# Reordered ScalarE, VectorE and TensorE work in layer 0's mixing and feed-forward phases, with the last layer-0 head pair's outputs handed over in halves

A Trainium2 kernel in raw Bass, reviewed for correctness before it was run.

## The reference

~~~python
import math
import jax, jax.numpy as jnp
from jax import lax
import numpy as np
D_MODEL = 1024
BATCH = 1
SEQ = 256
DEPTH = 2
POOL_WINDOWS = (2, 4, 8, 16)
N_POOL_GROUPS = 4
POOL_GROUP_DIM = 64
POOL_WIDTH = N_POOL_GROUPS * POOL_GROUP_DIM
DIFF_HEADS = 6
DIFF_HEAD_DIM = 64
DIFF_V_DIM = 2 * DIFF_HEAD_DIM
DIFF_QK = 2 * DIFF_HEADS * DIFF_HEAD_DIM
DIFF_WIDTH = DIFF_HEADS * DIFF_V_DIM
DIFF_QBLOCK = 128
CONV_CH = 256
CONV_WIDTH = 31
MOBA_HEADS = 6
MOBA_HEAD_DIM = 128
MOBA_WIDTH = MOBA_HEADS * MOBA_HEAD_DIM
MOBA_BLOCK = 256
MOBA_TOPK = 3
MOBA_QCHUNK = 16
MIX_WIDTH = POOL_WIDTH + DIFF_WIDTH
AB_IN = POOL_WIDTH + 2 * DIFF_QK + DIFF_WIDTH
CD_IN = 2 * CONV_CH + 3 * MOBA_WIDTH
D_FF = -(-8 * D_MODEL // (3 * 256)) * 256
N_AB = (DEPTH + 1) // 2
N_CD = DEPTH // 2
EPS = 1e-6
NEG = -1e30
kernel_name = "hybrid_pool_diffattn_conformer_moba_trunk"
def rms_norm(x, g):
    x32 = x.astype(jnp.float32)
    y = x32 * lax.rsqrt(jnp.mean(jnp.square(x32), axis=-1, keepdims=True) + EPS)
    return (y * g).astype(x.dtype)
def layer_norm(x, g, b):
    x32 = x.astype(jnp.float32)
    mu = jnp.mean(x32, axis=-1, keepdims=True)
    var = jnp.mean(jnp.square(x32 - mu), axis=-1, keepdims=True)
    return ((x32 - mu) * lax.rsqrt(var + EPS) * g + b).astype(x.dtype)
def multiscale_pool(u, w_groups, scale):
    B_, S, _ = u.shape
    u32 = u.astype(jnp.float32)
    cs = jnp.cumsum(u32, axis=1)
    cs = jnp.concatenate([jnp.zeros_like(cs[:, :1]), cs], axis=1)
    pos = jnp.arange(S)
    outs = []
    for g, w in enumerate(POOL_WINDOWS):
        sl = slice(g * POOL_GROUP_DIM, (g + 1) * POOL_GROUP_DIM)
        c = cs[:, :, sl]
        upper = c[:, 1:]
        lower = jnp.pad(c, ((0, 0), (w - 1, 0), (0, 0)))[:, :S]
        cnt = jnp.minimum(pos + 1, w).astype(jnp.float32)[None, :, None]
        outs.append((upper - lower) / cnt - u32[:, :, sl])
    d = jnp.stack(outs, axis=2).astype(u.dtype)
    y = jnp.einsum('bsgc,gcd->bsgd', d, w_groups)
    return y.reshape(B_, S, POOL_WIDTH) * scale
def diff_attention(q, k, v, lam_params, subln_g, lam_init):
    B_, S = q.shape[:2]
    lp = lam_params.astype(jnp.float32)
    lam = jnp.exp(jnp.sum(lp[0] * lp[1])) - jnp.exp(jnp.sum(lp[2] * lp[3])) + lam_init
    kh = k.transpose(0, 2, 1, 3)
    vh = v.transpose(0, 2, 1, 3)
    nblk = S // DIFF_QBLOCK
    qb = q.reshape(B_, nblk, DIFF_QBLOCK, 2 * DIFF_HEADS, DIFF_HEAD_DIM).transpose(1, 0, 3, 2, 4)
    key_pos = jnp.arange(S)
    scale = DIFF_HEAD_DIM ** -0.5
    def block(args):
        q_blk, bi = args
        s = jnp.einsum('bhqd,bhkd->bhqk', q_blk, kh).astype(jnp.float32) * scale
        q_pos = bi * DIFF_QBLOCK + jnp.arange(DIFF_QBLOCK)
        s = jnp.where(key_pos[None, :] <= q_pos[:, None], s, NEG)
        p = jax.nn.softmax(s, axis=-1).reshape(B_, DIFF_HEADS, 2, DIFF_QBLOCK, S)
        a = p[:, :, 0] - lam * p[:, :, 1]
        return jnp.einsum('bhqk,bhkd->bhqd', a.astype(vh.dtype), vh)
    o = lax.map(block, (qb, jnp.arange(nblk)))
    o = rms_norm(o, subln_g) * (1.0 - lam_init)
    return o.transpose(1, 0, 3, 2, 4).reshape(B_, S, DIFF_WIDTH)
def conformer_conv(u, conv_w, conv_b, ln_g, ln_b):
    h = u[..., :CONV_CH] * jax.nn.sigmoid(u[..., CONV_CH:])
    h = lax.conv_general_dilated(
        h, conv_w[:, None, :], window_strides=(1,), padding=[(CONV_WIDTH - 1, 0)],
        dimension_numbers=('NWC', 'WIO', 'NWC'), feature_group_count=CONV_CH) + conv_b
    return jax.nn.silu(layer_norm(h, ln_g, ln_b))
def moba_attention(q, k, v):
    B_, S = q.shape[:2]
    Sp = -(-S // MOBA_BLOCK) * MOBA_BLOCK
    pad = ((0, 0), (0, Sp - S), (0, 0), (0, 0))
    q, k, v = [jnp.pad(t, pad).transpose(0, 2, 1, 3) for t in (q, k, v)]
    nb = Sp // MOBA_BLOCK
    topk = min(MOBA_TOPK, nb)
    k_blocks = k.reshape(B_, MOBA_HEADS, nb, MOBA_BLOCK, MOBA_HEAD_DIM)
    v_blocks = v.reshape(B_, MOBA_HEADS, nb, MOBA_BLOCK, MOBA_HEAD_DIM)
    k_mean = jnp.mean(k_blocks.astype(jnp.float32), axis=3).astype(k.dtype)
    nch = Sp // MOBA_QCHUNK
    qc = q.reshape(B_, MOBA_HEADS, nch, MOBA_QCHUNK, MOBA_HEAD_DIM).transpose(2, 0, 1, 3, 4)
    b_idx = jnp.arange(B_)[:, None, None, None]
    h_idx = jnp.arange(MOBA_HEADS)[None, :, None, None]
    blk_ids = jnp.arange(nb)
    own_off = jnp.arange(MOBA_BLOCK)
    scale = MOBA_HEAD_DIM ** -0.5
    def chunk(args):
        q_c, ci = args
        start = ci * MOBA_QCHUNK
        i = start // MOBA_BLOCK
        q_pos = start + jnp.arange(MOBA_QCHUNK)
        gate = jnp.einsum('bhqd,bhnd->bhqn', q_c, k_mean).astype(jnp.float32)
        gate = jnp.where(blk_ids < i, gate, NEG)
        _, idx = lax.top_k(gate, topk)
        valid = idx < i
        k_sel = k_blocks[b_idx, h_idx, idx]
        v_sel = v_blocks[b_idx, h_idx, idx]
        s_sel = jnp.einsum('bhqd,bhqjkd->bhqjk', q_c, k_sel).astype(jnp.float32) * scale
        s_sel = jnp.where(valid[..., None], s_sel, NEG).reshape(B_, MOBA_HEADS, MOBA_QCHUNK, topk * MOBA_BLOCK)
        k_own = lax.dynamic_slice_in_dim(k, i * MOBA_BLOCK, MOBA_BLOCK, axis=2)
        v_own = lax.dynamic_slice_in_dim(v, i * MOBA_BLOCK, MOBA_BLOCK, axis=2)
        s_own = jnp.einsum('bhqd,bhkd->bhqk', q_c, k_own).astype(jnp.float32) * scale
        s_own = jnp.where(i * MOBA_BLOCK + own_off[None, :] <= q_pos[:, None], s_own, NEG)
        p = jax.nn.softmax(jnp.concatenate([s_sel, s_own], axis=-1), axis=-1)
        p_sel = p[..., :topk * MOBA_BLOCK].reshape(B_, MOBA_HEADS, MOBA_QCHUNK, topk, MOBA_BLOCK).astype(v.dtype)
        p_own = p[..., topk * MOBA_BLOCK:].astype(v.dtype)
        return (jnp.einsum('bhqjk,bhqjkd->bhqd', p_sel, v_sel)
                + jnp.einsum('bhqk,bhkd->bhqd', p_own, v_own))
    o = lax.map(chunk, (qc, jnp.arange(nch)))
    return o.transpose(1, 0, 3, 2, 4).reshape(B_, Sp, MOBA_WIDTH)[:, :S]
def setup_inputs(seed: int = 0) -> dict:
    key = jax.random.key(seed)
    ks = jax.random.split(key, 20)
    f32 = jnp.float32
    def nrm(k, shape, s):
        return jax.random.normal(k, shape, f32) * s
    return {
        "x": nrm(ks[0], (BATCH, SEQ, D_MODEL), 1.0),
        "norm_mix_g": 1.0 + nrm(ks[1], (DEPTH, D_MODEL), 0.02),
        "norm_ffn_g": 1.0 + nrm(ks[2], (DEPTH, D_MODEL), 0.02),
        "norm_final_g": 1.0 + nrm(ks[3], (D_MODEL,), 0.02),
        "ab_w_in": nrm(ks[4], (N_AB, D_MODEL, AB_IN), D_MODEL ** -0.5),
        "ab_w_out": nrm(ks[5], (N_AB, MIX_WIDTH, D_MODEL), MIX_WIDTH ** -0.5),
        "pool_w": nrm(ks[6], (N_AB, N_POOL_GROUPS, POOL_GROUP_DIM, POOL_GROUP_DIM), POOL_GROUP_DIM ** -0.5),
        "pool_scale": 1.0 + nrm(ks[7], (N_AB, POOL_WIDTH), 0.02),
        "diff_lambda": nrm(ks[8], (N_AB, 4, DIFF_HEAD_DIM), 0.1),
        "diff_subln_g": 1.0 + nrm(ks[9], (N_AB, DIFF_V_DIM), 0.02),
        "cd_w_in": nrm(ks[10], (N_CD, D_MODEL, CD_IN), D_MODEL ** -0.5),
        "cd_w_out": nrm(ks[11], (N_CD, MIX_WIDTH, D_MODEL), MIX_WIDTH ** -0.5),
        "conv_w": nrm(ks[12], (N_CD, CONV_WIDTH, CONV_CH), CONV_WIDTH ** -0.5),
        "conv_b": nrm(ks[13], (N_CD, CONV_CH), 0.02),
        "conv_ln_g": 1.0 + nrm(ks[14], (N_CD, CONV_CH), 0.02),
        "conv_ln_b": nrm(ks[15], (N_CD, CONV_CH), 0.02),
        "ffn_w_gate": nrm(ks[16], (DEPTH, D_MODEL, D_FF), D_MODEL ** -0.5),
        "ffn_w_up": nrm(ks[17], (DEPTH, D_MODEL, D_FF), D_MODEL ** -0.5),
        "ffn_w_down": nrm(ks[18], (DEPTH, D_FF, D_MODEL), D_FF ** -0.5),
    }
def reference(x, norm_mix_g, norm_ffn_g, norm_final_g, ab_w_in, ab_w_out, pool_w, pool_scale,
              diff_lambda, diff_subln_g, cd_w_in, cd_w_out, conv_w, conv_b, conv_ln_g, conv_ln_b,
              ffn_w_gate, ffn_w_up, ffn_w_down):
    B_, S, _ = x.shape
    h = x
    for layer in range(DEPTH):
        xn = rms_norm(h, norm_mix_g[layer])
        j = layer // 2
        if layer % 2 == 0:
            proj = xn @ ab_w_in[j]
            o = POOL_WIDTH
            u_pool = proj[..., :o]
            q = proj[..., o:o + DIFF_QK].reshape(B_, S, 2 * DIFF_HEADS, DIFF_HEAD_DIM)
            k = proj[..., o + DIFF_QK:o + 2 * DIFF_QK].reshape(B_, S, 2 * DIFF_HEADS, DIFF_HEAD_DIM)
            v = proj[..., o + 2 * DIFF_QK:].reshape(B_, S, DIFF_HEADS, DIFF_V_DIM)
            lam_init = 0.8 - 0.6 * math.exp(-0.3 * layer)
            y_a = multiscale_pool(u_pool, pool_w[j], pool_scale[j])
            y_b = diff_attention(q, k, v, diff_lambda[j], diff_subln_g[j], lam_init)
            mix = jnp.concatenate([y_a, y_b], axis=-1) @ ab_w_out[j]
        else:
            proj = xn @ cd_w_in[j]
            o = 2 * CONV_CH
            u_conv = proj[..., :o]
            q = proj[..., o:o + MOBA_WIDTH].reshape(B_, S, MOBA_HEADS, MOBA_HEAD_DIM)
            k = proj[..., o + MOBA_WIDTH:o + 2 * MOBA_WIDTH].reshape(B_, S, MOBA_HEADS, MOBA_HEAD_DIM)
            v = proj[..., o + 2 * MOBA_WIDTH:].reshape(B_, S, MOBA_HEADS, MOBA_HEAD_DIM)
            y_c = conformer_conv(u_conv, conv_w[j], conv_b[j], conv_ln_g[j], conv_ln_b[j])
            y_d = moba_attention(q, k, v)
            mix = jnp.concatenate([y_c, y_d], axis=-1) @ cd_w_out[j]
        h = h + mix
        hn = rms_norm(h, norm_ffn_g[layer])
        h = h + (jax.nn.silu(hn @ ffn_w_gate[layer]) * (hn @ ffn_w_up[layer])) @ ffn_w_down[layer]
    return rms_norm(h, norm_final_g)
_drawn_inputs = setup_inputs
def setup_inputs(seed=0):
    import zlib
    import numpy as np
    out = dict(_drawn_inputs(seed))
    spreads = {}
    factors = {'norm_ffn_g': 3.253,
     'norm_final_g': 3.013,
     'pool_scale': 7.182,
     'diff_subln_g': 3.933,
     'conv_b': 5.781,
     'conv_ln_g': 8.0,
     'conv_ln_b': 8.0}
    for name, (base, spread) in spreads.items():
        noise = np.random.default_rng([zlib.crc32(name.encode()), seed]).standard_normal(out[name].shape)
        drawn = base * np.exp(spread * noise) if base else spread * noise
        out[name] = __import__('jax').numpy.asarray(drawn.astype(out[name].dtype))
    for name, factor in factors.items():
        out[name] = (out[name] * factor).astype(out[name].dtype)
    return out
~~~

## The kernel before

This version passed the check below.

Parts that the change does not touch are left out, as marked.

~~~python
import math
from contextlib import ExitStack
import concourse.bass as bass
from concourse import mybir
F32 = mybir.dt.float32
F32R = mybir.dt.float32r
BF16 = mybir.dt.bfloat16
ALU = mybir.AluOpType
ACT = mybir.ActivationFunctionType
AX_X = mybir.AxisListType.X
P = 128
HALVES = 2
EPS = 1e-6
NEG = -1e30
POOL_WINDOWS = (2, 4, 8, 16)
LAM_INIT = 0.8 - 0.6 * math.exp(-0.3 * 0)
IDENT_MADE = 3
MASK_MADE = IDENT_MADE + 3
CONSTS_MADE = MASK_MADE + 1 + sum(1 + (w - 1) for w in POOL_WINDOWS)
CONV_SWISHED = 5
SLAB = 2048
PARTED = 4
FIRST_SLABS = 2
FIRST_PARTS = 3
RAW_SLOTS = 3
SLOTS = 6
LOADS = 2
OUT_ROWS = ((2, 0, 4, 6), (2, 4, 6, 0))
QK_BANKS = (((0, 1), (4, 5), (4, 5)), ((4, 5),) * 3)
Q_FIRST = (0, 3)
R_BANK = 2
SCORE_BANKS = ((0, 1, 2), (0, 1, 2), (6, 4, 5))
PROB_T_BANKS = ((6, 7), (6, 2), (6, 4))
POOL_BANK = 1
OUT_BANK = (3, 7, 5)
Y_BANK = ((3, 7, 6), (3, 7, 7))
def trunk(nc, x, x_cols, norm_mix_g, norm_ffn_g, norm_final_g, params_in, slabs, out):
    SEQ, D = x.shape
    KC = D // P
    POOL = 256
    DFF = 2816
    TAPS = 31
    CONV = 256
    HEADS = 6
    HD = 128
    WIDTH = HEADS * HD
    NCH = DFF // 256
    HALFD = D // 2
    assert SEQ == 2 * P and D == 1024 and DFF % 256 == 0 and POOL == 256 and CONV == 256
    NAT = (4, 5)
# ... lines 51 to 53 left out
    SLABS = ffn0[1] + 3 * NCH
# ... lines 55 to 64 left out
    with ctx:
        def sb(name, shape, dt=F32):
            return ctx.enter_context(nc.sbuf_tensor(name, shape, dt))
        def sem(name):
            return ctx.enter_context(nc.semaphore(name))
# ... lines 70 to 107 left out
        bank = ctx.enter_context(nc.psum_tensor("bank", [P, 8, 512], F32))
# ... lines 109 to 125 left out
        UPAD = 16
# ... lines 127 to 133 left out
        PAD = TAPS - 1
# ... lines 135 to 172 left out
        k_done = sem("k_done")
        scored = sem("scored")
        map_scored = sem("map_scored")
        nmax_ready = sem("nmax_ready")
        exp_done = sem("exp_done")
        probs_ready = sem("probs_ready")
        prob_t = sem("prob_t")
        probT_a = sem("probT_a")
        probT_b = sem("probT_b")
        o_done = sem("o_done")
        o_squared = sem("o_squared")
        o_ready = sem("o_ready")
        y_t = sem("y_t")
        y_hi = sem("y_hi")
        y_lo = sem("y_lo")
        lam_exp = sem("lam_exp")
        branch_t = sem("branch_t")
        branch_act = sem("branch_act")
        branch_dve = sem("branch_dve")
        branch_lo = sem("branch_lo")
        pooled = sem("pooled")
        conv_step = sem("conv_step")
        up_done = sem("up_done")
        tanh_done = sem("tanh_done")
        gated = sem("gated")
        act_ready = sem("act_ready")
        act_t = sem("act_t")
        at_hi = sem("at_hi")
        at_lo = sem("at_lo")
        dve_chain = sem("dve_chain")
        POWS = ([("norm", 0, 0), ("norm", 0, 1)] + [("head", j, 0) for j in range(3)]
                + [("norm", st, hf) for st in (1, 2) for hf in range(2)]
                + [("ln", 0, 0)] + [("norm", st, hf) for st in (3, 4) for hf in range(2)])
        def pow_no(kind, a, b=0):
            return POWS.index((kind, a, b)) + 1
        def slot(s):
            return s % SLOTS
        def norm_no(st, half=0, b=0):
            return 4 * (st - 1) + 2 * half + b
        def part_no(s, p=0):
            return FIRST_PARTS * s + p + 1 if s < FIRST_SLABS else FIRST_SLABS * (FIRST_PARTS - 1) + s + 1
        block = ctx.enter_context(nc.Block())
        @block.sync
        def _(sp):
            def into_slot(s):
                if in_register(s) or s >= RAW_SLOTS:
                    sp.wait_ge(lo_ready, s - RAW_SLOTS + 1)
            def load(s, static_slot=None):
                t = s if static_slot is None else static_slot
                into_slot(s)
                for c in (slice(0, SLAB // 2), slice(SLAB // 2, SLAB)):
# ... lines 224 to 308 left out
        def _(act):
            A = nc.scalar.activation
            def split_hi(s, static_slot=None, turn=None):
                t = s if static_slot is None else static_slot
                act.wait_ge(raw_loaded[t % RAW_SLOTS],
# ... lines 314 to 316 left out
                if static_slot is None and s < PARTED:
                    if s >= FIRST_SLABS:
                        part_his(s)
                    c = slice(FIRST_PARTS * 512 if s < FIRST_SLABS else SLAB // 2, SLAB)
                    A(w_hi[:, s, c], raw[:, s % RAW_SLOTS, c], ACT.Copy).then_inc(hi_ready, 1)
                else:
                    A(w_hi[:, t % SLOTS, :], raw[:, t % RAW_SLOTS, :], ACT.Copy).then_inc(hi_ready, 1)
            def part_his(s, p=0):
                if s < FIRST_SLABS:
                    act.wait_ge(first_loaded[FIRST_PARTS * s + p], 16)
                c = slice(p * 512, (p + 1) * 512) if s < FIRST_SLABS else slice(0, SLAB // 2)
                A(w_hi[:, s, c], raw[:, s % RAW_SLOTS, c], ACT.Copy).then_inc(part_hi, 1)
            def cols_his(*ks):
                for k in ks:
# ... lines 331 to 348 left out
            def norm_hi(st, half, blocks=(0, 1)):
                for b in blocks:
                    act.wait_ge(normed_t, norm_no(st, half, b) + 1)
                    A(xT_hi[:, half, 4 * b:4 * b + 4, :].rearrange("p k t -> p (k t)"), bank[:, 6 + b, :],
                      ACT.Copy).then_inc(xt_hi, 1)
            def q_evac(g, sub=0):
                l, j = divmod(g, 3)
                if g == 0:
                    act.wait_ge(*((q_done, 1) if sub == 0 else (slab_used, mix0[0] + NAT[0] + 2)))
                    A(qT[:, sub, :], bank[:, Q_FIRST[sub], 0:SEQ], ACT.Copy).then_inc((q_half, q_copied)[sub], 1)
                    return
                act.wait_ge(q_done, g + 1)
                last = A(qT.rearrange("p s t -> p (s t)"), bank[:, QK_BANKS[l][j][0], :], ACT.Copy)
                if l == 1:
                    if j == 0:
                        last.then_inc(q_half, 1)
                    act.wait_ge(slab_used, mix0[l] + NAT[l] + 2 * j + 2)
                    last = A(kT.rearrange("p s t -> p (s t)"), bank[:, 5, :], ACT.Copy)
                last.then_inc(q_copied, 1)
            def exps(l, j):
# ... lines 369 to 382 left out
                last.then_inc(exp_done, 1)
            def probT_evac(l, j):
                g = 3 * l + j
                for hd in range(1 + l):
                    act.wait_ge(prob_t, 2 * g + hd + 1)
                    A(probT[:, hd, :, :].rearrange("p b q -> p (b q)"), bank[:, PROB_T_BANKS[j][hd], 0:3 * P],
                      ACT.Copy).then_inc(probT_a, 1)
            def o_squares(j):
                act.wait_ge(o_done, j + 1)
                for i in range(4):
                    last = A(o_sb[:, i // 2, i % 2, :], bank[:, OUT_BANK[j], i * P:(i + 1) * P], ACT.Square,
                             accum_out=osq[:, i:i + 1])
                last.then_inc(o_squared, 1)
            def y_hi_evac(l, j):
                act.wait_ge(y_t, 3 * l + j + 1)
                A(yT_hi[:, :, 2 + 2 * j:4 + 2 * j, :],
                  bank[:, Y_BANK[l][j], :].rearrange("p (h k t) -> p h k t", h=2, k=2), ACT.Copy).then_inc(y_hi, 1)
            def mix0_act():
                split_his(4, 5)
                for half in range(HALVES):
                    norm_squares(0, half)
                split_his(6)
                for half in range(HALVES):
                    act.wait_ge(pow_done, pow_no("norm", 0, half))
                    act.wait_ge(slab_used, 2)
                    A(v[:, half, 0:512], bank[:, 4 + half, :], ACT.Copy, scale=rstd[:, half:half + 1])\
                        .then_inc(nat_copied, 1)
                for half in range(HALVES):
                    act.wait_ge(slab_used, 4)
                    A(u_sb[:, half, :], bank[:, 6 + half, 0:POOL], ACT.Copy, scale=rstd[:, half:half + 1])
                    A(v[:, half, 512:768], bank[:, 6 + half, 256:512], ACT.Copy, scale=rstd[:, half:half + 1])\
                        .then_inc(nat_copied, 1)
                act.wait_ge(rows_t, 1)
                for i in range(2):
                    last = A(rT[:, i, :], bank[:, R_BANK, 0:SEQ], ACT.Copy)
                last.then_inc(rows_copied, 1)
                split_his(7)
                q_evac(0)
                act.wait_ge(branch_t, 1)
                act.wait_ge(consts, CONSTS_MADE)
                A(u_in[:, :, UPAD:], bank[:, 6, :].rearrange("p (c t) -> p c t", c=2), ACT.Copy).then_inc(branch_act, 1)
                split_his(8)
                q_evac(0, 1)
                act.wait_ge(lam_exp, 1)
                A(lam_t[:, 2:4], lam_t[:, 0:2], ACT.Exp).then_inc(lam_exp, 1)
                split_his(9)
                exps(0, 0)
                split_his(10, 11)
                q_evac(1)
                probT_evac(0, 0)
                o_squares(0)
                exps(0, 1)
                split_his(12, 13)
                q_evac(2)
                y_hi_evac(0, 0)
                probT_evac(0, 1)
                act.wait_ge(branch_t, 2)
                for c in range(2):
                    A(yT_hi[:, :, c, :], bank[:, POOL_BANK, c * 256:(c + 1) * 256].rearrange("p (h t) -> p h t", h=2),
                      ACT.Copy, scale=chan[:, c, TAPS + 3:TAPS + 4]).then_inc(branch_act, 1)
                o_squares(1)
                exps(0, 2)
# ... lines 445 to 451 left out
            def mix1_act():
# ... lines 453 to 456 left out
                def v_evac(half):
                    act.wait_ge(*((nat_done, 2) if half == 0 else (slab_used, m + 4)))
                    A(v[:, half, 0:512], bank[:, 5, :], ACT.Copy).then_inc(nat_copied, 1)
                def last_v_evac(half):
                    act.wait_ge(*((nat_done, 3) if half == 0 else (slab_used, m + 5)))
                    A(v[:, half, 512:768], bank[:, 4 + half, 0:256], ACT.Copy).then_inc(nat_copied, 1)
                gate_tanh(0)
                split_his(m + 4)
# ... lines 465 to 500 left out
                A(yT_hi[:, :, 0:2, :].rearrange("p h c t -> p c h t"),
                  conv_acc.rearrange("p c (h t) -> p c h t", h=2), ACT.Copy, scale=0.5).then_inc(branch_act, 1)
                split_his(f + 2)
            def last_scale(half):
# ... lines 505 to 508 left out
            def ffn_act(l):
                U = 2 * NCH * l
# ... lines 511 to 516 left out
                def at_hi_evac(n, p, ip, half):
                    act.wait_ge(act_t, U + n + 1)
                    A(actT_hi[:, half, 2 * ip:2 * ip + 2, :].rearrange("p k t -> p (k t)"),
                      bank[:, 6 + p, 0:256], ACT.Copy).then_inc(at_hi, 1)
                f = ffn0[l]
                norm_squares(2 * l + 1, 0)
# ... lines 523 to 541 left out
                    split(0)
                    tanh(i, 0, 0)
                    at_hi_evac(2 * i - 1, 1, 1 - p, 1)
                    split(1)
                    tanh(i, 1, 1)
                    at_hi_evac(2 * i, 0, p, 0)
                    split(2)
                with act.Fori(2, NCH - 1, 2) as i:
                    chunk(i, 0)
                    chunk(i + 1, 1)
                last = NCH - 1
                nxt, st = f + 3 * NCH, 2 * l + 2
                split_his(nxt - 1)
                tanh(last, 0, 0)
                at_hi_evac(2 * last - 1, 1, 1 - last % 2, 1)
                split_his(nxt)
                at_hi_evac(2 * last, 0, last % 2, 0)
                split_his(nxt + 1)
                norm_squares(st, 0)
                split_his(nxt + 2)
                tanh(last, 1, 1)
                if l == 0:
                    norm_hi(st, 0, (0,))
                at_hi_evac(2 * last + 1, 1, last % 2, 1)
                if l == 0:
                    norm_hi(st, 0, (1,))
                split_his(nxt + 3)
                if l == 1:
                    last_scale(0)
                norm_squares(st, 1)
                if l == 1:
                    last_scale(1)
            act.dma_start(first_cols, x_cols[:, 0:KC + SEQ]).then_inc(cols_loaded[0], 16)
            act.dma_start(x_rest[:, 1, :], cols_of[:, 1, :]).then_inc(cols_loaded[1], 16)
            act.wait_ge(consts, 1)
            A(lam_t[:, 0:1], power[:, 0:1], ACT.Copy)
            for s in range(FIRST_SLABS):
                for p in range(FIRST_PARTS):
# ... lines 580 to 590 left out
        def _(dve):
            V = nc.vector
            chain = [0]
            def link(ins):
                chain[0] += 1
                ins.then_inc(dve_chain, 1)
                dve.wait_ge(dve_chain, chain[0])
            def split_lo(s, static=None):
                t = s if static is None else static
                parted = static is None and s < PARTED
# ... lines 601 to 604 left out
                V.tensor_tensor(w_lo[:, t % SLOTS, c], raw[:, t % RAW_SLOTS, c],
                                w_hi[:, t % SLOTS, c].bitcast(F32), ALU.subtract).then_inc(lo_ready, 1)
            def part_los(s, p=0):
                dve.wait_ge(part_hi, part_no(s, p))
# ... lines 609 to 615 left out
            def cols_los(*ks):
                for k in ks:
                    if k == 0:
                        dve.wait_ge(cols_loaded[0], 16)
                        V.tensor_scalar(xT_hi[:, :, 0, :], x_in[0].rearrange("p (n t) -> p n t", n=HALVES), gcol[:, 0:1],
                                        None, ALU.mult).then_inc(col0_hi, 1)
                        dve.wait_ge(col0_hi, 1)
                    else:
# ... lines 624 to 627 left out
            def norm_rows():
# ... lines 629 to 638 left out
                link(V.tensor_scalar(rscale[:, :], rstd[:, 0:HALVES], float(64) ** -0.5, None, ALU.mult))
            def norm_add(st, half):
                for b in range(2):
                    if half and b:
# ... lines 643 to 654 left out
            def norm_scale(st, half):
# ... lines 656 to 669 left out
                for b in range(2):
                    c = slice(b * HALFD, (b + 1) * HALFD)
                    V.scalar_tensor_tensor(xn[:, c], h[:, half, c], rstd[:, half:half + 1], gain[:, c],
                                           ALU.mult, ALU.mult).then_inc(normed, 1)
            def norm_lo(st, half, blocks=(0, 1)):
                for b in blocks:
                    dve.wait_ge(xt_hi, norm_no(st, half, b) + 1)
                    hi = xT_hi[:, half, 4 * b:4 * b + 4, :].rearrange("p k t -> p (k t)")
                    lo = xT_lo[:, half, 4 * b:4 * b + 4, :].rearrange("p k t -> p (k t)")
                    V.tensor_tensor(lo, bank[:, 6 + b, :], hi.bitcast(F32), ALU.subtract).then_inc(xt_lo, 1)
            def k_evac(g):
                if g == 0:
# ... lines 682 to 703 left out
            def combine(j):
                for q, pq in ((0, p0), (1, p1)):
# ... lines 706 to 709 left out
                    for hd in range(2):
                        last = V.tensor_scalar(pq[:, 2 * hd, :], pq[:, 2 * hd, :],
                                               rsum[:, 4 * q + 2 * hd:4 * q + 2 * hd + 1], None, ALU.mult)
                    link(last)
                    for hd in range(2):
                        last = V.scalar_tensor_tensor(
                            pq[:, 2 * hd, :], pq[:, 2 * hd + 1, :],
                            rsum[:, 4 * q + 2 * hd + 1:4 * q + 2 * hd + 2], pq[:, 2 * hd, :], ALU.mult, ALU.add)
                last.then_inc(probs_ready, 1)
            def normalize(j):
                dve.wait_ge(exp_done, 2 * (3 + j) + 2)
                both = lambda t: t[:, :].rearrange("p (q m) -> p q m", q=2)[:, :, 0:2]
                link(V.reciprocal(both(rsum), both(sums)))
                for q, pq in ((0, p0), (1, p1)):
                    for hd in range(2):
                        last = V.tensor_scalar(pq[:, hd, :], pq[:, hd, :], rsum[:, 4 * q + hd:4 * q + hd + 1],
                                               None, ALU.mult)
                last.then_inc(probs_ready, 1)
            def probT_evac(j):
                dve.wait_ge(prob_t, 2 * j + 2)
                V.tensor_copy(probT[:, 1, :, :].rearrange("p b q -> p (b q)"),
                              bank[:, PROB_T_BANKS[j][1], 0:3 * P]).then_inc(probT_b, 1)
            def o_ask(j):
                dve.wait_ge(o_squared, j + 1)
                V.tensor_scalar(osq[:, :], osq[:, :], 1.0 / HD, EPS, ALU.mult, ALU.add).then_inc(pow_asked, 1)
            def o_norm(j):
                dve.wait_ge(pow_done, pow_no("head", j))
                for i in range(4):
                    last = V.scalar_tensor_tensor(o_sb[:, i // 2, i % 2, :], bank[:, OUT_BANK[j], i * P:(i + 1) * P],
                                                  osq[:, i:i + 1], subg[:, :], ALU.mult, ALU.mult)
                last.then_inc(o_ready, 1)
            def y_lo_evac(l, j):
                dve.wait_ge(y_hi, 3 * l + j + 1)
                V.tensor_tensor(yT_lo[:, :, 2 + 2 * j:4 + 2 * j, :],
                                bank[:, Y_BANK[l][j], :].rearrange("p (h k t) -> p h k t", h=2, k=2),
                                yT_hi[:, :, 2 + 2 * j:4 + 2 * j, :].bitcast(F32), ALU.subtract).then_inc(y_lo, 1)
            def prepare():
                dve.wait_ge(params_loaded, 16)
                prod = lam_in[:, :, :].rearrange("p (a b) n -> p a b n", b=2)
                link(V.tensor_tensor(prod[:, :, 0, :], prod[:, :, 0, :], prod[:, :, 1, :], ALU.mult))
                V.reduce_sum(lam_t[:, 0:2], prod[:, :, 0, :], AX_X).then_inc(lam_exp, 1)
                link(V.memset(coef[:, :], 1.0))
                link(V.tensor_scalar(subg[:, :], subg[:, :], 1.0 - LAM_INIT, None, ALU.mult))
                link(V.tensor_scalar(chan_half[:, :, :], chan[:, :, TAPS + 1:TAPS + 3], 0.5, None, ALU.mult))
            def lambda_coef():
                dve.wait_ge(lam_exp, 2)
                link(V.tensor_scalar(lam_t[:, 0:1], lam_t[:, 3:4], lam_t[:, 2:3], -LAM_INIT,
                                     ALU.subtract, ALU.add))
                odd = coef[:, :].rearrange("p (a b) -> p a b", b=2)[:, :, 1]
                link(V.tensor_scalar(odd, odd, lam_t[:, 0:1], None, ALU.mult))
            def pool_means():
                dve.wait_ge(branch_act, 1)
                link(V.tensor_tensor(u_even[:, :, 1:], u_in[:, :, 1:], u_in[:, :, :-1], ALU.add))
                link(V.tensor_tensor(u_odd[:, :, 3:], u_even[:, :, 3:], u_even[:, :, 1:-2], ALU.add))
                link(V.tensor_tensor(u_even[:, 1, 7:], u_odd[:, 1, 7:], u_odd[:, 1, 3:-4], ALU.add))
                link(V.tensor_tensor(u_odd[64:P, 1, 15:], u_even[64:P, 1, 15:], u_even[64:P, 1, 7:-8], ALU.add))
                V.tensor_tensor(dT[0:64, :, :], u_even[0:64, :, UPAD:], per_count[0:64, :, :], ALU.mult)
                link(V.tensor_tensor(dT[64:P, :, :], u_odd[64:P, :, UPAD:], per_count[64:P, :, :], ALU.mult))
                V.tensor_tensor(dT[:, :, :], dT[:, :, :], u_in[:, :, UPAD:], ALU.subtract).then_inc(pooled, 1)
            def mix0_dve():
                split_los(4, 5)
                norm_rows()
                prepare()
                split_los(6)
                k_evac(0)
                split_los(7, 8)
                maxima(0, 0)
                split_los(9)
                lambda_coef()
                combine(0)
                split_los(10)
                probT_evac(0)
                k_evac(1)
                pool_means()
                o_ask(0)
                maxima(0, 1)
                split_los(11)
                o_norm(0)
                combine(1)
                split_los(12)
                k_evac(2)
                probT_evac(1)
                y_lo_evac(0, 0)
                split_los(13)
                dve.wait_ge(branch_act, 3)
                for c in range(2):
                    last = V.scalar_tensor_tensor(
                        yT_lo[:, :, c, :], bank[:, POOL_BANK, c * 256:(c + 1) * 256].rearrange("p (h t) -> p h t", h=2),
                        chan[:, c, TAPS + 3:TAPS + 4], yT_hi[:, :, c, :].bitcast(F32), ALU.mult, ALU.subtract)
                last.then_inc(branch_lo, 1)
                o_ask(1)
# ... lines 801 to 827 left out
            def mix1_dve():
# ... lines 829 to 868 left out
                link(last)
                V.tensor_scalar(meansq[:, 2:4], mv[:, :, 1], EPS, None, ALU.add).then_inc(pow_asked, 1)
                normalize(2)
                dve.wait_ge(pow_done, pow_no("ln", 0))
# ... lines 873 to 888 left out
                for half in range(HALVES):
                    last = V.scalar_tensor_tensor(
                        yT_lo[:, half, 0:2, :], conv_acc[:, :, half * P:(half + 1) * P], 0.5,
                        yT_hi[:, half, 0:2, :].bitcast(F32), ALU.mult, ALU.subtract)
                last.then_inc(branch_lo, 1)
            def ffn_dve(l):
                U = 2 * NCH * l
                def activate(n, p):
                    dve.wait_ge(tanh_done, U + n + 1)
                    V.scalar_tensor_tensor(tmp_a[:, p, :], tmp_t[:, p, :], 1.0, bank[:, 4 + p, 0:256],
                                           ALU.add, ALU.mult).then_inc(gated, 1)
                    dve.wait_ge(gated, U + n + 1)
                    V.scalar_tensor_tensor(tmp_a[:, p, :], tmp_a[:, p, :], 0.5, bank[:, 4 + p, 256:512],
                                           ALU.mult, ALU.mult).then_inc(act_ready, 1)
                def at_lo_evac(n, np_, ip, half):
                    dve.wait_ge(at_hi, U + n + 1)
                    hi = actT_hi[:, half, 2 * ip:2 * ip + 2, :].rearrange("p k t -> p (k t)")
                    lo = actT_lo[:, half, 2 * ip:2 * ip + 2, :].rearrange("p k t -> p (k t)")
                    V.tensor_tensor(lo, bank[:, 6 + np_, 0:256], hi.bitcast(F32), ALU.subtract).then_inc(at_lo, 1)
                f = ffn0[l]
                if l == 1:
                    split_los(f + 2)
                norm_add(2 * l + 1, 0)
                norm_scale(2 * l + 1, 0)
                if l == 0:
                    split_los(f + 2)
                norm_lo(2 * l + 1, 0)
                norm_add(2 * l + 1, 1)
                norm_scale(2 * l + 1, 1)
                split_los(f + 3)
                activate(0, 0)
                norm_lo(2 * l + 1, 1)
                split_los(f + 4)
                activate(1, 1)
                at_lo_evac(0, 0, 0, 0)
                split_los(f + 5)
                activate(2, 0)
                split_los(f + 6, f + 7)
                at_lo_evac(1, 1, 1, 0)
                activate(3, 1)
                at_lo_evac(2, 0, 0, 1)
                def chunk(i, p):
                    s = up_slab(l, i) + 3
# ... lines 932 to 942 left out
                last = NCH - 1
                nxt, st = f + 3 * NCH, 2 * l + 2
                split_los(nxt - 1)
                activate(2 * last, 0)
                at_lo_evac(2 * last - 1, 1, 1 - last % 2, 1)
                at_lo_evac(2 * last, 0, last % 2, 0)
                split_los(nxt)
                norm_add(st, 0)
                norm_scale(st, 0)
                split_los(nxt + 1)
# ... lines 953 to 974 left out
        def _(pe):
            T = nc.tensor
# ... lines 977 to 983 left out
            def w_part(s, c0, n):
                return w_hi[:, slot(s), c0:c0 + n], w_lo[:, slot(s), c0:c0 + n]
            def unit(s, static, half, b, width=512, slabs=2, release=False, done=None, st=None,
                     midway=None):
                per = KC // slabs
# ... lines 989 to 1052 left out
            def first_qk_chunk():
# ... lines 1054 to 1062 left out
                qk_tile(0, 0, 1, q1, 0, release=True)
            def qk_chunk(l, j, subs=range(4)):
                for sub in subs:
                    if j == 1 - l and sub % 2 == 0:
# ... lines 1067 to 1070 left out
            def scores(l, j):
# ... lines 1072 to 1081 left out
                if l == 0:
                    T.matmul(bank[:, b0, :].rearrange("p (m k) -> p m k", m=4), ident_b[:, :], mask_b[:, :, :],
                             start=True, stop=False)
                    def early(i, sub):
                        r, c = slice(64 * i, 64 * i + 64), (2 * sub + i) * P
                        return T.matmul(bank[:, b0, c:c + P], qT[r, sub, 0:P], kT[r, sub, 0:P], start=False, stop=i + sub == 2)
                    def late(i, sub):
                        r, c = slice(64 * i, 64 * i + 64), 256 * sub
# ... lines 1090 to 1100 left out
                    early(1, 1)
                    for i in range(2):
                        last = T.matmul(bank[:, b1[i], :].rearrange("p (m k) -> p m k", m=2)[:, :, P:2 * P],
                                        ident_b[:, :], mask_b[:, 0:2, :], start=False, stop=True)
                    last.then_inc(scored, 1)
                    return
                T.matmul(bank[:, b0, 0:2 * P].rearrange("p (m k) -> p m k", m=2), ident_b[:, :], mask_b[:, 0:2, :],
                         start=True, stop=False)
                for sub in range(2):
                    T.matmul(bank[:, b0, sub * P:(sub + 1) * P], qT[:, sub, 0:P], kT[:, sub, 0:P], start=False, stop=sub == 1)
                for sub in range(2):
                    T.matmul(bank[:, b1[0], 256 * sub:256 * sub + 256], qT[:, sub, P:2 * P], kT[:, sub, :],
                             start=sub == 0, stop=False)
                T.matmul(bank[:, b1[0], :].rearrange("p (m k) -> p m k", m=2)[:, :, P:2 * P],
                         ident_b[:, :], mask_b[:, 0:2, :], start=False, stop=True).then_inc(scored, 1)
            def attend(l, j, between=None):
                g = 3 * l + j
                step = 2 if l == 0 else 1
                pe.wait_ge(probs_ready, g + 1)
                for hd in range(2):
                    b = PROB_T_BANKS[j][hd]
                    m = step * hd
                    for i, src in enumerate((p0[:, m, :], p1[:, m, 0:P], p1[:, m, P:2 * P])):
                        last = T.transpose(bank[:, b, i * P:(i + 1) * P], src, ident[:, :])
                    last.then_inc(prob_t, 1)
                if between:
                    between()
                for hd in range(2):
                    if l == 0:
                        pe.wait_ge((probT_a, probT_b)[hd], j + 1)
                    else:
                        pe.wait_ge(probT_a, 3 + 2 * j + hd + 1)
                    head = slice((2 * j + hd) * P, (2 * j + hd + 1) * P)
                    if l == 0:
                        o = bank[:, OUT_BANK[j], hd * P:(hd + 1) * P]
                        T.matmul(o, probT[:, hd, 0, :], v[:, 0, head], start=True, stop=True)
                        o = bank[:, OUT_BANK[j], (2 + hd) * P:(3 + hd) * P]
                        T.matmul(o, probT[:, hd, 1, :], v[:, 0, head], start=True, stop=False)
                        last = T.matmul(o, probT[:, hd, 2, :], v[:, 1, head], start=False, stop=True)
                    else:
                        o = bank[:, Y_BANK[1][j], :].rearrange("p (h k t) -> p h k t", h=2, k=2)[:, :, hd, :]
                        T.matmul(o, v[:, 0, head], probT[:, hd, 0:2, :], start=True, stop=False)
                        last = T.matmul(o[:, 1, :], v[:, 1, head], probT[:, hd, 2, :], start=False, stop=True)
                last.then_inc(o_done if l == 0 else y_t, 1)
            def y_transposes(j):
                pe.wait_ge(o_ready, j + 1)
                for i in range(4):
                    last = T.transpose(bank[:, Y_BANK[0][j], i * P:(i + 1) * P], o_sb[:, i // 2, i % 2, :], ident[:, :])
                last.then_inc(y_t, 1)
            def rows_product(s, static, half, b, act_hi, act_lo, first, last_slab):
                pe.wait_ge(lo_ready, s + 1)
                for k in range(2):
                    hi, lo = w_part(static, k * D + b * HALFD, HALFD)
                    last = split_product(bank[:, 2 * half + b, :], act_hi[:, k, :], act_lo[:, k, :],
                                         hi, lo, first and k == 0, last_slab and k == 1)
                if half and b:
                    last.then_inc(slab_used, 1)
                elif last_slab:
                    last.then_inc(acc_done, 1)
            def out_slab(l, o, half, blocks=(0, 1)):
                k0 = OUT_ROWS[l][o]
                for b in blocks:
                    if k0:
                        pe.wait_ge(y_lo, 3 * l + k0 // 2)
                    else:
                        pe.wait_ge(branch_lo, l + 1)
                    if l == 0 and o == 0 and half == 0 and b:
                        pe.wait_ge(branch_lo, 1)
                    rows_product(out0[l] + o, out0[l] + o, half, b, yT_hi[:, half, k0:k0 + 2, :],
                                 yT_lo[:, half, k0:k0 + 2, :], o == 0, o == 3)
            def pool_transposes():
                pe.wait_ge(nat_copied, 4)
                for c in range(2):
                    for half in range(HALVES):
                        last = T.transpose(bank[:, 6, c * 256 + half * P:c * 256 + (half + 1) * P],
                                           u_sb[:, half, c * P:(c + 1) * P], ident[:, :])
                last.then_inc(branch_t, 1)
            def pool_map():
# ... lines 1179 to 1207 left out
            def mix(l):
# ... lines 1209 to 1211 left out
                    first_unit(2, 6)
                else:
                    unit(m, m, 0, 4, done=nat_done, st=st)
                    unit(m + 2, m + 2, 0, 5, done=nat_done, midway=lambda: norm_transposes(st, 1))
                    pe.wait_ge(branch_dve, 2)
                    unit(m, m, 1, 4, release=True, st=st)
                    pe.wait_ge(nat_copied, 5)
                    unit(m + 2, m + 2, 1, 5, release=True)
                    gated_transposes()
                    unit(m + 4, m + 4, 0, 4, 256, 1, done=nat_done)
                    pe.wait_ge(nat_copied, 6)
                    unit(m + 4, m + 4, 1, 5, 256, 1, release=True)
                if l == 0:
                    first_qk_chunk()
                    scores(l, 0)
                    qk_chunk(l, 1)
                    attend(l, 0)
                    scores(l, 1)
                else:
                    qk_chunk(l, 0)
                    pe.wait_ge(q_half, 2)
                    qk_chunk(l, 1, (0,))
                    scores(l, 0)
                    qk_chunk(l, 1, (1, 2, 3))
                    attend(l, 0, lambda: scores(l, 1))
                qk_chunk(l, 2)
                if l == 0:
                    y_transposes(0)
                    attend(l, 1, pool_map)
                    scores(l, 2)
                    out_slab(l, 0, 0)
                    out_slab(l, 0, 1, (0,))
                    y_transposes(1)
                    out_slab(l, 0, 1, (1,))
                    out_slab(l, 1, 0, (0,))
                    attend(l, 2, lambda: out_slab(l, 1, 0, (1,)))
                    out_slab(l, 1, 1)
                    out_slab(l, 2, 0, (0,))
# ... lines 1250 to 1257 left out
                else:
                    attend(l, 1, conv_transposes)
                    scores(l, 2)
                    out_slab(l, 0, 0)
                    out_slab(l, 0, 1)
                    attend(l, 2, lambda: out_slab(l, 1, 0, (0,)))
                    out_slab(l, 1, 0, (1,))
                    layer_norm_transposes()
# ... lines 1266 to 1274 left out
            def ffn(l):
                U, f = 2 * NCH * l, ffn0[l]
                def up(i, half, n, static, st=None, midway=None):
                    if in_register(n) or n >= 2:
                        pe.wait_ge(act_ready, U + n - 1)
                    unit(up_slab(l, i), static, half, 4 + (half if in_register(i) or i >= 2 else i),
                         release=half == 1, done=up_done, st=st, midway=midway)
                def transposes(n, p):
# ... lines 1283 to 1288 left out
                    last.then_inc(act_t, 1)
                def down(i, n, static, half, ip, first=False, final=False, between=None):
                    pe.wait_ge(at_lo, U + n + 1)
                    for b in range(2):
# ... lines 1293 to 1336 left out
_INS = ["x", "x_cols", "norm_mix_g", "norm_ffn_g", "norm_final_g", "params_in", "slabs"]
def kernel(**inputs):
# ... lines 1339 to 1351 left out
    a["params_in"] = _np.concatenate(
        [a["pool_w"].reshape(2, 2, 64, 64).transpose(1, 2, 0, 3).reshape(128, 128),
         _np.tile(a["diff_subln_g"].reshape(1, 128), (128, 1)), _np.tile(a["diff_lambda"].reshape(1, 256), (128, 1)),
         channel.reshape(2, 128, -1).transpose(1, 0, 2).reshape(128, -1)], axis=1)
    def columns(k0, nk, *blocks):
        return _np.concatenate([m[k0 * 128:(k0 + nk) * 128, c:c + w].reshape(nk, 128, w).transpose(1, 0, 2)
                                for m, c, w in blocks], axis=2).reshape(128, SLAB)
# ... lines 1359 to 1381 left out
    for name in _INS:
        t = _np.ascontiguousarray(a[name])
        arrays[f"in_{name}"] = t
        args.append(nc.dram_tensor(f"in_{name}", t.shape, _mybir.dt.from_np(t.dtype), kind="ExternalInput").ap())
    args.append(nc.dram_tensor("out", a["x"].shape, _mybir.dt.float32, kind="ExternalOutput").ap())
# ... lines 1387 to 1390 left out
~~~

## The change

The change shortens waits on the critical path of a hand-synchronised trunk kernel. The last layer-0 head pair is now split into high and low parts one sequence half at a time, through the new semaphores `y_half_hi` and `y_half_lo`, so the output projection of half 0 can start before half 1 is ready. `attend` is cut into `turn_probs` and `weigh_values`, so that the last projection tile of chunk 1 covers the evacuation of the transposed probabilities. Several weight-slab splits move behind work that other engines are waiting for.

~~~diff
--- before.py
+++ after.py
@@ -184,8 +184,10 @@
         o_ready = sem("o_ready")
         y_t = sem("y_t")
         y_hi = sem("y_hi")
         y_lo = sem("y_lo")
+        y_half_hi = sem("y_half_hi")
+        y_half_lo = sem("y_half_lo")
         lam_exp = sem("lam_exp")
         branch_t = sem("branch_t")
         branch_act = sem("branch_act")
         branch_dve = sem("branch_dve")
@@ -394,8 +396,13 @@
                              accum_out=osq[:, i:i + 1])
                 last.then_inc(o_squared, 1)
             def y_hi_evac(l, j):
                 act.wait_ge(y_t, 3 * l + j + 1)
+                if (l, j) == (0, 2):
+                    for half in range(HALVES):
+                        A(yT_hi[:, half, 6:8, :].rearrange("p k t -> p (k t)"),
+                          bank[:, Y_BANK[0][2], 256 * half:256 * half + 256], ACT.Copy).then_inc((y_half_hi, y_hi)[half], 1)
+                    return
                 A(yT_hi[:, :, 2 + 2 * j:4 + 2 * j, :],
                   bank[:, Y_BANK[l][j], :].rearrange("p (h k t) -> p h k t", h=2, k=2), ACT.Copy).then_inc(y_hi, 1)
             def mix0_act():
                 split_his(4, 5)
@@ -420,10 +427,10 @@
                 q_evac(0)
                 act.wait_ge(branch_t, 1)
                 act.wait_ge(consts, CONSTS_MADE)
                 A(u_in[:, :, UPAD:], bank[:, 6, :].rearrange("p (c t) -> p c t", c=2), ACT.Copy).then_inc(branch_act, 1)
+                q_evac(0, 1)
                 split_his(8)
-                q_evac(0, 1)
                 act.wait_ge(lam_exp, 1)
                 A(lam_t[:, 2:4], lam_t[:, 0:2], ACT.Exp).then_inc(lam_exp, 1)
                 split_his(9)
                 exps(0, 0)
@@ -553,11 +560,10 @@
                 nxt, st = f + 3 * NCH, 2 * l + 2
                 split_his(nxt - 1)
                 tanh(last, 0, 0)
                 at_hi_evac(2 * last - 1, 1, 1 - last % 2, 1)
-                split_his(nxt)
                 at_hi_evac(2 * last, 0, last % 2, 0)
-                split_his(nxt + 1)
+                split_his(nxt, nxt + 1)
                 norm_squares(st, 0)
                 split_his(nxt + 2)
                 tanh(last, 1, 1)
                 if l == 0:
@@ -738,8 +744,16 @@
                     last = V.scalar_tensor_tensor(o_sb[:, i // 2, i % 2, :], bank[:, OUT_BANK[j], i * P:(i + 1) * P],
                                                   osq[:, i:i + 1], subg[:, :], ALU.mult, ALU.mult)
                 last.then_inc(o_ready, 1)
             def y_lo_evac(l, j):
+                if (l, j) == (0, 2):
+                    for half in range(HALVES):
+                        dve.wait_ge(*((y_half_hi, 1), (y_hi, 3))[half])
+                        V.tensor_tensor(yT_lo[:, half, 6:8, :].rearrange("p k t -> p (k t)"),
+                                        bank[:, Y_BANK[0][2], 256 * half:256 * half + 256],
+                                        yT_hi[:, half, 6:8, :].rearrange("p k t -> p (k t)").bitcast(F32),
+                                        ALU.subtract).then_inc((y_half_lo, y_lo)[half], 1)
+                    return
                 dve.wait_ge(y_hi, 3 * l + j + 1)
                 V.tensor_tensor(yT_lo[:, :, 2 + 2 * j:4 + 2 * j, :],
                                 bank[:, Y_BANK[l][j], :].rearrange("p (h k t) -> p h k t", h=2, k=2),
                                 yT_hi[:, :, 2 + 2 * j:4 + 2 * j, :].bitcast(F32), ALU.subtract).then_inc(y_lo, 1)
@@ -771,11 +785,11 @@
                 norm_rows()
                 prepare()
                 split_los(6)
                 k_evac(0)
-                split_los(7, 8)
+                split_los(7)
                 maxima(0, 0)
-                split_los(9)
+                split_los(8, 9)
                 lambda_coef()
                 combine(0)
                 split_los(10)
                 probT_evac(0)
@@ -909,12 +923,12 @@
                 if l == 1:
                     split_los(f + 2)
                 norm_add(2 * l + 1, 0)
                 norm_scale(2 * l + 1, 0)
+                norm_lo(2 * l + 1, 0)
+                norm_add(2 * l + 1, 1)
                 if l == 0:
                     split_los(f + 2)
-                norm_lo(2 * l + 1, 0)
-                norm_add(2 * l + 1, 1)
                 norm_scale(2 * l + 1, 1)
                 split_los(f + 3)
                 activate(0, 0)
                 norm_lo(2 * l + 1, 1)
@@ -1112,20 +1126,23 @@
                     T.matmul(bank[:, b1[0], 256 * sub:256 * sub + 256], qT[:, sub, P:2 * P], kT[:, sub, :],
                              start=sub == 0, stop=False)
                 T.matmul(bank[:, b1[0], :].rearrange("p (m k) -> p m k", m=2)[:, :, P:2 * P],
                          ident_b[:, :], mask_b[:, 0:2, :], start=False, stop=True).then_inc(scored, 1)
-            def attend(l, j, between=None):
-                g = 3 * l + j
+            def turn_probs(l, j):
                 step = 2 if l == 0 else 1
-                pe.wait_ge(probs_ready, g + 1)
+                pe.wait_ge(probs_ready, 3 * l + j + 1)
                 for hd in range(2):
                     b = PROB_T_BANKS[j][hd]
                     m = step * hd
                     for i, src in enumerate((p0[:, m, :], p1[:, m, 0:P], p1[:, m, P:2 * P])):
                         last = T.transpose(bank[:, b, i * P:(i + 1) * P], src, ident[:, :])
                     last.then_inc(prob_t, 1)
+            def attend(l, j, between=None):
+                turn_probs(l, j)
                 if between:
                     between()
+                weigh_values(l, j)
+            def weigh_values(l, j):
                 for hd in range(2):
                     if l == 0:
                         pe.wait_ge((probT_a, probT_b)[hd], j + 1)
                     else:
@@ -1159,9 +1176,11 @@
                     last.then_inc(acc_done, 1)
             def out_slab(l, o, half, blocks=(0, 1)):
                 k0 = OUT_ROWS[l][o]
                 for b in blocks:
-                    if k0:
+                    if (l, k0, half) == (0, 6, 0):
+                        pe.wait_ge(y_half_lo, 1)
+                    elif k0:
                         pe.wait_ge(y_lo, 3 * l + k0 // 2)
                     else:
                         pe.wait_ge(branch_lo, l + 1)
                     if l == 0 and o == 0 and half == 0 and b:
@@ -1223,10 +1242,12 @@
                     unit(m + 4, m + 4, 1, 5, 256, 1, release=True)
                 if l == 0:
                     first_qk_chunk()
                     scores(l, 0)
-                    qk_chunk(l, 1)
-                    attend(l, 0)
+                    qk_chunk(l, 1, (0, 1, 2))
+                    turn_probs(l, 0)
+                    qk_chunk(l, 1, (3,))
+                    weigh_values(l, 0)
                     scores(l, 1)
                 else:
                     qk_chunk(l, 0)
                     pe.wait_ge(q_half, 2)
~~~

## The check

The check is the build for the chip, then a run in the instruction-level simulator with its race detector on. The run must end, and the outputs must be finite and agree with the reference within bounds. The ways it can end:

A. it passes
B. a data race: two accesses to the same memory (SBUF, PSUM or DRAM) that nothing orders, a PSUM bank conflict among them
C. a semaphore race: a wait that different increments can meet, or an increment or clear that is not ordered with a wait and can change what the wait sees
D. deadlock or hang: instructions wait on each other for ever, whether the build finds the cycle, the simulator stops, or the run times out
E. NaN or inf turns up in an output or on the way
F. wrong values: finite, but they differ from the reference by more than the check allows
G. a read of memory that was never written or still holds another tile's data, or an access out of bounds
H. the build refuses the kernel: no space, an operand or instruction that the hardware rules do not allow, or a check of the builder such as low-precision accumulation
I. the chip stops the program with an error

## The review, before the run

**1. Evacuation of `Y_BANK[0][2]`, bank 6: the place that deserves the least trust.**

Before, ScalarE copied all 512 columns in one instruction. VectorE then waited for `y_hi` and subtracted from the same bank, so the two engines were strictly ordered on bank 6.

Now ScalarE issues two copies:
- half 0 reads `bank[:, 6, 0:256]` and raises `y_half_hi`;
- half 1 reads `bank[:, 6, 256:512]` and raises `y_hi`.

VectorE's half 0 waits only on `(y_half_hi, 1)` and then reads `bank[:, 6, 0:256]`. Nothing orders that read with ScalarE's half-1 read of the same bank on the same 128 partitions. ScalarE starts half 1 directly after half 0, while the semaphore is releasing VectorE. At 256 columns each, the two reads last long enough to overlap.

The bytes are disjoint and both accesses are reads, so this is no ordinary data race. The Trainium skill's page "PSUM — Partial Sum Buffer" nevertheless counts a ScalarE read beside a VectorE read of one bank and quadrant as a collision, even at disjoint columns. It says to guard by bank rather than by address.

The visible parts of the rest of the kernel keep that rule:
- `norm_hi`/`norm_lo` hand over per block, with each block in its own bank `6 + b`.
- Layer-0 `probT_evac` gives ScalarE and VectorE separate banks.
- The pool output is copied in two pieces from `POOL_BANK`, but VectorE waits for both with `dve.wait_ge(branch_act, 3)`.

The open question is whether the detector counts read against read.

**2. Semaphore counts: safe.**
- `y_half_hi` and `y_half_lo` each get one increment and are waited on at 1.
- `y_hi` and `y_lo` still rise once per `(l, j)`, so 3 means that half 1 of `(0, 2)` is done, and layer 1's 4 to 6 are unchanged.
- `OUT_ROWS[0][3]` is 6, so `out_slab(0, 3, 0)` takes the new wait and half 1 waits `y_lo` 3.
- ScalarE's half-0 write reaches TensorE through VectorE's `y_half_lo`.

**3. Layout: safe.** Columns `256 * half` onward are `(k t)` of the old `(h k t)`. Rows `6:8` equal `2 + 2j : 4 + 2j` at j = 2. The halves of `yT_hi` and `yT_lo` are disjoint.

**4. TensorE order in layer 0: safe.**
- `turn_probs(0, 0)` waits `probs_ready` 1. That needs `exps(0, 0)` and `combine(0)`, which need slabs up to 9. Slabs 8 and 9 reuse the slots of slabs 2 and 3, so neither needs tile 3 of chunk 1.
- Slab 13 is the one that reuses slab 7's slot, and its split comes after `exps(0, 1)`.
- The transposes write banks 6 and 7, while chunk 1 uses banks 4 and 5, so its groups stay undisturbed.
- VectorE's `probT_evac(0)` precedes `k_evac(1)`, which matches transposes before tile 3.

**5. Slab 8 moved: safe.** ScalarE's `q_evac(0, 1)` waits `slab_used` 6, which needs slabs 4 and 5 only. `maxima(0, 0)` needs `scored` 1, which does not need slab 8. The load of slab 9 waits `lo_ready` 7 and that of slab 10 waits 8; both are met before `maxima`. The load of slab 11 waits 9, and ScalarE needs it only after `exps(0, 0)`.

**6. Feed-forward moves: probably safe.** `split_his(nxt)` now follows `at_hi_evac(2 * last, ...)`. VectorE already did `at_lo_evac(2 * last, ...)` before `split_los(nxt)`, so no new cycle appears. Moving `split_los(f + 2)` behind `norm_lo` and `norm_add` could block if ScalarE needed slab f+5 first, since that load waits for the low part of f+2. The omitted ScalarE lines leave a small doubt.

**7. Reuse of bank 6: safe.** The next transposes into it wait on `normed`, which VectorE raises after `y_lo_evac(0, 2)`; that in turn waited for ScalarE's half 1.

**8. Numerics and the build.** The arithmetic is the same and no read is new to uninitialised memory. Two more semaphores should fit.

Chances: A 0.38, B 0.54, C 0.01, D 0.04, E 0.005, F 0.01, G 0.005, H 0.005, I 0.005.

Forecast: B.

## The result

The version failed with a data race.

~~~text
PsumBankConflict: PSUM bank conflict (core 0): DVE READ(bank) and the earlier Activation READ(bank) both use PSUM bank 6, partitions 0-31, and nothing orders them: the earlier instruction is Activation instruction #97 and engine DVE is only synchronized with Activation instructions through #96. Two engines may not access one 2048-byte PSUM bank within the same 32-partition quadrant at the same time, reads included and whether or not their bytes overlap (here partitions 0-127 on Activation and 0-127 on DVE): the bank is one single-ported RAM per partition and the hardware does not arbitrate. On trn2 the NEFF runs to completion and NRT reports TRAINIUM_NC_ERROR_TYPE_PSUM_COLLISION (NRT_EXEC_COMPLETED_WITH_ERR, code 1004), a colliding read can return corrupted data and a colliding Activation or DVE write is mostly dropped; measured for every pairing of a PE write, an Activation read or write and a DVE read or write in one block, clean across quadrants and across banks. Order the two with a semaphore wait, or put them on different banks. (neuron-cc's scheduler fences such pairs, in a pass concourse does not run; Tile serializes the accesses to each PSUM bank.)
Prior Instruction I-586 : ACT Activation out=[dt.float32r@yT_hi_set+1792:[[2048, 128], [1, 256]]] in=[dt.float32@bank_set+3328:[[4096, 128], [1, 256]], 0, 1, 0] func=ActivationFunctionType.Copy  update:S[y_hi]++1
Current Instruction I-1283 : DVE TensorTensor wait:S[y_half_hi]>=1 out=[dt.float32r@yT_lo_set+768:[[2048, 128], [1, 256]]] in=[dt.float32@bank_set+3072:[[4096, 128], [1, 256]], dt.float32@yT_hi_set+768:[[2048, 128], [1, 256]]] op=AluOpType.subtract  update:S[y_half_lo]++1
~~~

## The repair

A later version passed the same check. Against the failing version:

~~~diff
--- before.py
+++ after.py
@@ -179,19 +179,18 @@
         prob_t = sem("prob_t")
         probT_a = sem("probT_a")
         probT_b = sem("probT_b")
         o_done = sem("o_done")
         o_squared = sem("o_squared")
         o_ready = sem("o_ready")
         y_t = sem("y_t")
         y_hi = sem("y_hi")
         y_lo = sem("y_lo")
-        y_half_hi = sem("y_half_hi")
         y_half_lo = sem("y_half_lo")
         lam_exp = sem("lam_exp")
         branch_t = sem("branch_t")
         branch_act = sem("branch_act")
         branch_dve = sem("branch_dve")
         branch_lo = sem("branch_lo")
         pooled = sem("pooled")
         conv_step = sem("conv_step")
         up_done = sem("up_done")
@@ -391,23 +390,18 @@
                       ACT.Copy).then_inc(probT_a, 1)
             def o_squares(j):
                 act.wait_ge(o_done, j + 1)
                 for i in range(4):
                     last = A(o_sb[:, i // 2, i % 2, :], bank[:, OUT_BANK[j], i * P:(i + 1) * P], ACT.Square,
                              accum_out=osq[:, i:i + 1])
                 last.then_inc(o_squared, 1)
             def y_hi_evac(l, j):
                 act.wait_ge(y_t, 3 * l + j + 1)
-                if (l, j) == (0, 2):
-                    for half in range(HALVES):
-                        A(yT_hi[:, half, 6:8, :].rearrange("p k t -> p (k t)"),
-                          bank[:, Y_BANK[0][2], 256 * half:256 * half + 256], ACT.Copy).then_inc((y_half_hi, y_hi)[half], 1)
-                    return
                 A(yT_hi[:, :, 2 + 2 * j:4 + 2 * j, :],
                   bank[:, Y_BANK[l][j], :].rearrange("p (h k t) -> p h k t", h=2, k=2), ACT.Copy).then_inc(y_hi, 1)
             def mix0_act():
                 split_his(4, 5)
                 for half in range(HALVES):
                     norm_squares(0, half)
                 split_his(6)
                 for half in range(HALVES):
                     act.wait_ge(pow_done, pow_no("norm", 0, half))
@@ -739,27 +733,26 @@
                 dve.wait_ge(o_squared, j + 1)
                 V.tensor_scalar(osq[:, :], osq[:, :], 1.0 / HD, EPS, ALU.mult, ALU.add).then_inc(pow_asked, 1)
             def o_norm(j):
                 dve.wait_ge(pow_done, pow_no("head", j))
                 for i in range(4):
                     last = V.scalar_tensor_tensor(o_sb[:, i // 2, i % 2, :], bank[:, OUT_BANK[j], i * P:(i + 1) * P],
                                                   osq[:, i:i + 1], subg[:, :], ALU.mult, ALU.mult)
                 last.then_inc(o_ready, 1)
             def y_lo_evac(l, j):
+                dve.wait_ge(y_hi, 3 * l + j + 1)
                 if (l, j) == (0, 2):
                     for half in range(HALVES):
-                        dve.wait_ge(*((y_half_hi, 1), (y_hi, 3))[half])
                         V.tensor_tensor(yT_lo[:, half, 6:8, :].rearrange("p k t -> p (k t)"),
                                         bank[:, Y_BANK[0][2], 256 * half:256 * half + 256],
                                         yT_hi[:, half, 6:8, :].rearrange("p k t -> p (k t)").bitcast(F32),
                                         ALU.subtract).then_inc((y_half_lo, y_lo)[half], 1)
                     return
-                dve.wait_ge(y_hi, 3 * l + j + 1)
                 V.tensor_tensor(yT_lo[:, :, 2 + 2 * j:4 + 2 * j, :],
                                 bank[:, Y_BANK[l][j], :].rearrange("p (h k t) -> p h k t", h=2, k=2),
                                 yT_hi[:, :, 2 + 2 * j:4 + 2 * j, :].bitcast(F32), ALU.subtract).then_inc(y_lo, 1)
             def prepare():
                 dve.wait_ge(params_loaded, 16)
                 prod = lam_in[:, :, :].rearrange("p (a b) n -> p a b n", b=2)
                 link(V.tensor_tensor(prod[:, :, 0, :], prod[:, :, 0, :], prod[:, :, 1, :], ALU.mult))
                 V.reduce_sum(lam_t[:, 0:2], prod[:, :, 0, :], AX_X).then_inc(lam_exp, 1)
                 link(V.memset(coef[:, :], 1.0))
~~~

## Which parts matter

Each of these was run through the same check:

- only the part of the repair at lines 400 to 404 (from `if (l, j) == (0, 2):`) of the failing version: deadlocked ("DeadlockException: Deadlock detected! / simulate(): machine quiescent with 20 timeline(s) still parked — deadlock: /   core 0 I-117: parked on SemWait { wait: SyncWait { sync_type: semaphore, id: 125, ant_name: Some("lo_ready"), wait_mode: sem_ge_imm, wait_value: Some(16), wait_reg: None }, receive_overhead_ns: 0 }")
- only the part of the repair at lines 748 to 750 (from `if (l, j) == (0, 2):`) of the failing version: passed the check
- only the part of the repair at lines 756 to 756 (from `dve.wait_ge(y_hi, 3 * l + j + 1)`) of the failing version: failed with a data race, as before

## Why

**The fault.** The outputs of the last layer-0 head pair lie in `Y_BANK[0][2]`, which is bank 6. The failing version hands them from ScalarE to VectorE in two halves.

ScalarE runs two copies back to back:

`bank[:, Y_BANK[0][2], 256 * half:256 * half + 256], ACT.Copy).then_inc((y_half_hi, y_hi)[half], 1)`

Half 0 raises `y_half_hi` and half 1 raises `y_hi`. VectorE subtracts from the same bank, and its half 0 waits only for the first of these:

`dve.wait_ge(*((y_half_hi, 1), (y_hi, 3))[half])`

That wait covers ScalarE's half-0 copy and nothing after it. ScalarE's half-1 copy and VectorE's half-0 subtract therefore have no order between them. Both read bank 6 on all 128 partitions.

**The message, by arithmetic.** A bank is 512 fp32 columns, so bank 6 starts at element 6 × 512 = 3072.
- The earlier instruction reads from `bank_set+3328`, which is 3072 + 256. That is half 1, and it carries `update:S[y_hi]++1`.
- The later instruction reads from `bank_set+3072`, which is half 0. It waits on `S[y_half_hi]>=1`.
- VectorE is "only synchronized with Activation instructions through #96", and the conflicting instruction is #97. This fits the code: the half-0 copy that released VectorE is followed directly by the half-1 copy.

The columns are disjoint and both sides only read. The tool counts the whole 2048-byte bank within a 32-partition quadrant, "reads included and whether or not their bytes overlap".

**What cures it.** The part at lines 748 to 750 puts `dve.wait_ge(y_hi, 3 * l + j + 1)` at the top of `y_lo_evac` and drops the per-half wait. For `(0, 2)` the wait is for 3, which the half-1 copy raises. VectorE's first read of bank 6 then comes after ScalarE's last one. This part alone passed the check. It is a real ordering and does not merely silence the checker. The early release to TensorE survives, since VectorE still raises `y_half_lo` after its own half 0.

**What does not.**
- Lines 400 to 404 merge ScalarE's two copies into one. Alone, this deadlocked. VectorE still waits for `y_half_hi` to reach 1, and the code that raised it is gone. The printed `lo_ready` wait for 16 fits a waiter further down, because VectorE raises `lo_ready` in `split_lo`. The message does not name the waiter's engine, and VectorE's code after `o_ask(1)` is left out.
- Line 756 is the old `y_hi` wait of the other head pairs. Removing it alone still failed with a data race. It becomes redundant only once the wait stands at the top.
- Removing the declaration of `y_half_hi` is tidying. That edit by itself was not run.

The passing run keeps the moved slab splits, the division into `turn_probs` and `weigh_values`, and the `y_half_lo` wait in `out_slab`. None of them caused the failure.

**Not settled.** The text of the third run's race is not printed. Without line 756 the other head pairs have no `y_hi` wait at all, so that run may have met a different pair of instructions.

## On a chip

Yes, if the two reads overlap in time: the Trainium skill's page "PSUM — Partial Sum Buffer" reports that a ScalarE read beside a VectorE read of one bank and quadrant raised the collision error in every execute measured, disjoint columns included, with colliding reads mostly returning wrong data. Here `yT_hi` or `yT_lo` could take wrong values and the run would end with status 1004. An overlap is likely if VectorE has already reached its wait, because ScalarE goes on to half 1 directly after half 0, with no wait between them, and the completion of half 0 releases VectorE, but this kernel was not run on a chip.

## The review in hindsight

The review was right, and it named the bank, both engines and the missing edge. The deciding step was: "Nothing orders that read with ScalarE's half-1 read of the same bank on the same 128 partitions." It reached this by asking what the wait on `y_half_hi` covers, and by counting the bank as the unit instead of the bytes.

It was too hesitant in one place. It called it an "open question" whether the detector counts read against read, and left 0.38 on a pass. The rule it had just cited includes reads against reads. The pool output, which it also cited, shows the kernel waiting for both ScalarE copies with `dve.wait_ge(branch_act, 3)` before VectorE reads that output.

At least one claim went further than the printed code. Section 7 says that the next transposes into bank 6 wait on `normed`, but TensorE's wait there is among the lines left out. The passing run of the one-part repair bears out the safe verdicts on the other moves, as far as the simulator checks them.

## What to carry to other kernels

When one PSUM evacuation is cut into pieces so that a second engine can start early, check which bank and quadrant each piece lies in. Two engines may not be in one bank and quadrant at once, even at disjoint columns and even when both only read, so for pieces that share a bank and quadrant, check that the second engine's accesses are ordered with every access of the first, for instance by a wait for the first engine's last one. Early release can still be available at the next stage, where the data is in SBUF, as `y_half_lo` shows. When such a handover is undone, change the wait together with the increment, so that the second engine waits on a semaphore that is still raised: in one partial run the increment went alone and the run deadlocked.
